# A change to a kernel

A Trainium2 kernel in raw Bass. Each change is traced through the code before it is run; then its result is given, and at the end why.

## The inputs

From the reference program:

~~~python
D_MODEL = 2048
BATCH = 1
SEQ = 256
DEPTH = 1
HEAD_DIM = 128
N_HEADS = D_MODEL // HEAD_DIM
MIX_W = N_HEADS * HEAD_DIM
A_HEADS = 3 * N_HEADS // 8
C_HEADS = N_HEADS // 4
B_HEADS = N_HEADS - A_HEADS - C_HEADS
A_W = A_HEADS * HEAD_DIM
B_W = B_HEADS * HEAD_DIM
C_W = C_HEADS * HEAD_DIM
DIL_PATTERNS = ((128, 1), (512, 4), (2048, 16))
BAND_BLK = 128
NSA_KV = 2
NSA_GROUP = B_HEADS // NSA_KV
KV_W = NSA_KV * HEAD_DIM
CMP_LEN = 32
CMP_STRIDE = 16
SLC_LEN = 64
SLC_TOPN = 8
NSA_WINDOW = 512
FORCE = 1e4
MOBA_BLK = 256
MOBA_TOPK = 3
GATHER_QBLK = 16
REL_BUCKETS = 32
REL_MAX_DIST = 1024
PEER_HEADS = 8
PEER_NKEYS = 128
PEER_EXPERTS = PEER_NKEYS * PEER_NKEYS
PEER_DQ = 256
PEER_TOPK = 16
PEER_TOKBLK = 128
PLE_DIM = 256
EPS = 1e-6
PROJ_SPLITS = (A_W, A_W, A_W, B_W, KV_W, KV_W, KV_W, KV_W, KV_W, KV_W, 3 * B_HEADS, C_W, C_W, C_W)
PROJ_COLS = sum(PROJ_SPLITS)
PROJ_BOUNDS = tuple(int(c) for c in np.cumsum(PROJ_SPLITS)[:-1])
_drawn_inputs = setup_inputs
def setup_inputs(seed: int = 0) -> dict:
    key = jax.random.key(seed)
    k = jax.random.split(key, 20)
    f32 = jnp.float32
    def nrm(kk, shape, scale):
        return jax.random.normal(kk, shape, f32) * scale
    return {
        'x': nrm(k[0], (BATCH, SEQ, D_MODEL), 1.0),
        'p': nrm(k[1], (DEPTH, BATCH, SEQ, PLE_DIM), 1.0),
        'ln_mix': 1.0 + nrm(k[2], (DEPTH, D_MODEL), 0.02),
        'w_in': nrm(k[3], (DEPTH, D_MODEL, PROJ_COLS), D_MODEL ** -0.5),
        'cmp_wk': nrm(k[4], (DEPTH, CMP_LEN, HEAD_DIM, HEAD_DIM), (CMP_LEN * HEAD_DIM) ** -0.5),
        'cmp_wv': nrm(k[5], (DEPTH, CMP_LEN, HEAD_DIM, HEAD_DIM), (CMP_LEN * HEAD_DIM) ** -0.5),
        'cmp_pos': nrm(k[6], (DEPTH, CMP_LEN, HEAD_DIM), 0.1),
        'out_norm': 1.0 + nrm(k[7], (DEPTH, MIX_W), 0.02),
        'w_out': nrm(k[8], (DEPTH, MIX_W, D_MODEL), MIX_W ** -0.5),
        'rel_bias': nrm(k[9], (REL_BUCKETS, N_HEADS), 0.5),
        'ln_ffn': 1.0 + nrm(k[10], (DEPTH, D_MODEL), 0.02),
        'peer_wq': nrm(k[11], (DEPTH, D_MODEL, PEER_HEADS * PEER_DQ), D_MODEL ** -0.5),
        'peer_keys': nrm(k[12], (DEPTH, PEER_HEADS, 2, PEER_NKEYS, PEER_DQ // 2), (PEER_DQ // 2) ** -0.5),
        'peer_u': nrm(k[13], (DEPTH, PEER_EXPERTS, D_MODEL), D_MODEL ** -0.5),
        'peer_v': nrm(k[14], (DEPTH, PEER_EXPERTS, D_MODEL), PEER_HEADS ** -0.5),
        'ln_ple': 1.0 + nrm(k[15], (DEPTH, D_MODEL), 0.02),
        'ple_gate': nrm(k[16], (DEPTH, D_MODEL, D_MODEL), D_MODEL ** -0.5),
        'ple_proj': nrm(k[17], (DEPTH, PLE_DIM, D_MODEL), PLE_DIM ** -0.5),
        'ln_final': 1.0 + nrm(k[18], (D_MODEL,), 0.02),
    }
def setup_inputs(seed=0):
    import zlib
    import numpy as np
    out = dict(_drawn_inputs(seed))
    spreads = {}
    factors = {'out_norm': 2.83, 'ln_ffn': 8.617, 'ln_ple': 64.0, 'ln_final': 8.126}
    for name, (base, spread) in spreads.items():
        noise = np.random.default_rng([zlib.crc32(name.encode()), seed]).standard_normal(out[name].shape)
        drawn = base * np.exp(spread * noise) if base else spread * noise
        out[name] = __import__('jax').numpy.asarray(drawn.astype(out[name].dtype))
    for name, factor in factors.items():
        out[name] = (out[name] * factor).astype(out[name].dtype)
    return out
~~~

## The kernel

This version passes the check below. Parts that the changes do not touch are left out, as marked.

~~~python
import math
import numpy as np
import concourse.bass as bass
from concourse import mybir
SEQ, D, HD = 256, 2048, 128
P = 128
TT = SEQ // P
KT = D // P
A_H, B_H, C_H, KV = 6, 6, 4, 2
NH = A_H + B_H + C_H
GROUP = B_H // KV
GATES = 3 * B_H
CMP_LEN, CMP_STRIDE = 32, 16
NCMP = (SEQ - CMP_LEN) // CMP_STRIDE + 1
# ... lines 15 to 17 left out
BUCKETS, MAX_DIST = 32, 1024
EPS = 1e-6
# ... lines 20 to 22 left out
QA, KA, VA = 0, A_H, 2 * A_H
QB = 3 * A_H
KC, VC = QB + B_H, QB + B_H + KV
KS, VS, KW, VW = VC + KV, VC + 2 * KV, VC + 3 * KV, VC + 4 * KV
QC = VW + KV
KCC, VCC = QC + C_H, QC + 2 * C_H
UNITS = VCC + C_H
GATE_COL = QC * P
V_GROUPS = {u // 2 for u in (*range(VA, VA + A_H), *range(VS, VS + KV), *range(VW, VW + KV), *range(VCC, VCC + C_H))}
IN_ORDER = [KC // 2, VC // 2, *range(QB // 2, KC // 2), KS // 2, VS // 2, KW // 2, VW // 2,
            *[(u + 2 * n) // 2 for n in range(A_H // 2) for u in (QA, KA, VA)],
            QC // 2, KCC // 2, QC // 2 + 1, KCC // 2 + 1, VCC // 2, VCC // 2 + 1]
AT_GROUP = {g: n for n, g in enumerate(IN_ORDER)}
Q_UNIT = [*range(QA, QA + A_H), *range(QB, QB + B_H), *range(QC, QC + C_H)]
SQ_UNIT = [*range(KA, KA + A_H), *range(KS, KS + B_H), *range(KCC, KCC + C_H)]
CHUNK_K, CHUNK_C = 8, 256
XP, XK = 4, 4
WQ_K, WQ_RING = 8, 4
WQ_PER = KT // WQ_K
RING = 4
# ... lines 43 to 51 left out
TOKB = 4
RLEN = 384
# ... lines 54 to 81 left out
class Steps:
    def __init__(self, eng, sem):
        self.eng, self.sem, self.n, self.base = eng, sem, 0, 0
    def did(self, ins):
        ins.then_inc(self.sem, 1)
        self.n += 1
    def wait(self):
        self.eng.wait_ge(self.sem, self.base + self.n)
    def wait_apart(self):
        self.wait()
        self.eng.nop(nofuse=True)
    def enter(self, turn, per_turn):
        self.before, self.per_turn = self.n, per_turn
# ... lines 95 to 98 left out
def build(nc, x, p, ln_mix, w_in, cmp_wk, cmp_wv, cmp_pos, out_norm, w_out, rel_bias, ln_ffn,
# ... lines 100 to 104 left out
    def at(name, offset, shape, dt=fp32):
        return nc.alloc_sbuf_tensor_at(name, shape, dt, offset=base + offset)
    def placer(start):
        cursor = [start]
        def place(name, shape, dt=fp32):
            o = cursor[0]
            cursor[0] += -(-int(np.prod(shape[1:])) * size[dt] // 32) * 32
            return at(name, o, shape, dt)
        return place, cursor
    KB = 1024
# ... lines 115 to 123 stand in the diff
    raw = [at(f"raw{r}", (40 + 8 * r) * KB, [P, CHUNK_K, CHUNK_C]) for r in range(RING)]
    whi = [at(f"whi{b}", (72 + 8 * b) * KB, [P, CHUNK_K, CHUNK_C], f32r) for b in range(2)]
    wlo = [at(f"wlo{b}", (88 + 8 * b) * KB, [P, CHUNK_K, CHUNK_C], f32r) for b in range(2)]
    xthi = at("xthi", 104 * KB, [P, KT, SEQ], f32r)
    xtlo = at("xtlo", 120 * KB, [P, KT, SEQ], f32r)
    pr = at("pr", 136 * KB, [P, UNITS, SEQ])
    o_att = 0
    sc = [at(f"sc{b}", o_att + b * 1536, [P, RLEN]) for b in range(2)]
    pb = [at(f"pb{b}", o_att + 3072 + b * 1536, [P, RLEN]) for b in range(3)]
    gatest = at("gatest", o_att + 3072, [GATES, SEQ])
    pts = [at(f"pts{b}", o_att + 7680 + b * 1536, [P, RLEN]) for b in range(2)]
    wcmp = [at("wk_cmp", 136 * KB, [P, CMP_LEN, HD]), at("wv_cmp", 172 * KB, [P, CMP_LEN, HD])]
    orms = at("orms", 184 * KB, [P, 3, SEQ])
    wqraw = [at(f"wqraw{r}", (40, 48, 56, 152)[r] * KB, [P, WQ_K, CHUNK_C]) for r in range(WQ_RING)]
# ... lines 138 to 173 left out
    tabl = place("tabl", [BUCKETS + 2, NH + RLEN])
# ... lines 175 to 192 left out
    ident = place("ident", [P, P])
    ones = place("ones", [P, P])
    posn = at("posn", 200 * KB + 1024, [CMP_LEN, HD])
    ongn = at("ongn", 200 * KB + 1536, [NH, HD])
    gainn = at("gainn", 200 * KB + 2048, [2 * KT, HD])
# ... lines 198 to 212 left out
    rstd = place("rstd", [P, TT])
# ... lines 214 to 225 left out
    gmix = place("gmix", [P, KT])
# ... lines 227 to 231 left out
    bank = [banks[:, b, :] for b in range(8)]
    X_BANKS = [(4, 8), (0, 4)]
    iotap = bank[2][:, 0:NKEYS]
    v_blocks = [slice(sum(VCOLS[:b]), sum(VCOLS[:b + 1])) for b in range(VBLK)]
    xps = [banks[:, a:b, :].rearrange("p b c -> p (b c)") for a, b in X_BANKS]
    rsmall = nc.dram_tensor("bias_of_heads", (1, NH * RLEN), fp32, kind="Internal").ap()
    rdram = nc.dram_tensor("bias_by_distance", (P, NH * RLEN), fp32, kind="Internal").ap()
    ppdram = nc.dram_tensor("p_projected", (P, TT, D), fp32, kind="Internal").ap()
    def sem(name):
        return nc.alloc_semaphore(name)
# ... lines 242 to 249 stand in the diff
    norms = ["mix", "ffn", "ple", "fin"]
    norm_sq = {n: sem(f"{n}_squared") for n in norms[:3]}
    norm_root = {n: sem(f"{n}_root") for n in norms[:3]}
    norm_done = {n: sem(f"{n}_normed") for n in norms}
    tr_done = {n: sem(f"{n}_transposed") for n in norms[1:3]}
    tr_hi = {n: sem(f"{n}_xthi") for n in norms[:3]}
    tr_lo = {n: sem(f"{n}_xtlo") for n in ("mix", "ple")}
    stages = ["in", "out", "wq", "gate"]
    landed = [sem(f"weights_landed{r}") for r in range(RING)]
    hi_ready = {s: sem(f"{s}_whi") for s in stages if s != "wq"}
    lo_ready = {s: sem(f"{s}_wlo") for s in stages if s != "wq"}
    mm_done = {s: sem(f"{s}_products") for s in stages}
    evac = {s: sem(f"{s}_evacuated") for s in stages}
    NG = {"in": UNITS * P // CHUNK_C, "out": D // CHUNK_C, "wq": D // CHUNK_C, "gate": D // CHUNK_C}
    TURNS_BEFORE = {s: sum(NG[t] // 2 for t in stages[:n]) for n, s in enumerate(stages)}
    small_tr, small_sb = sem("small_transposed"), sem("small_copied")
    r_mm, r_sb, r_out, bias_in = sem("r_mm"), sem("r_sb"), sem("r_out"), sem("bias_in")
    r_small = sem("r_small")
    gate_hi, gate_lo, gate_mm, gate_sig = sem("gate_hi"), sem("gate_lo"), sem("gate_mm"), sem("gate_sig")
    gate_tr, gate_sb, cmp_tr = sem("gates_transposed"), sem("gates_copied"), sem("cmp_values_transposed")
    xcmp_ready, cmp_mm, cmp_sb = sem("xcmp_ready"), sem("cmp_mm"), sem("cmp_sb")
# ... lines 271 to 300 left out
    CALLS = calls()
# ... lines 302 to 306 left out
    GATE_AT, GATE_TR_AT, CMP_AT, CMP_TR_AT = 3, 5, (12, 13, 15, 17), (18, 19)
# ... lines 308 to 329 left out
    WIDE_BANKS = {"out": [(0, 1), (4, 5)], "gate": [(0, 1), (3, 4)]}
    def wide(chunk_tile):
        return chunk_tile[:, :, :].rearrange("p (a b) c -> p a (b c)", b=2)
    def group_sum(stage, g):
        n, h = divmod(g, 2)
        if n < WIDE_TURNS:
            a = WIDE_BANKS[stage][n % 2][0]
            return banks[:, a:a + TT, h * CHUNK_C:(h + 1) * CHUNK_C]
        return bank[WIDE_BANKS[stage][n % 2][h]][:, :].rearrange("p (t c) -> p t c", t=TT)
    def products_for(g):
        return RING * (g // 2 + 1) if g // 2 < WIDE_TURNS else 2 * g + 2
    def weights_of(stage):
        return {"in": w_in, "out": w_out, "gate": ple_gate}[stage]
    block = nc.Block()
# ... lines 344 to 352 stand in the diff
                wide_view = w[0].rearrange("(h k q) c -> q h k c", q=P, k=CHUNK_K // 2)
                def turn(i, peeled, narrow=False):
                    for r in range(RING):
                        if not peeled:
                            sp.wait_ge(lo_ready[stage], i * RING + r - RING + 1)
                        elif after:
                            sp.wait_ge(lo_ready[after], 2 * NG[after] - RING + r + 1)
                        col = (2 * i + r // 2) * CHUNK_C
                        if stage == "gate" and not peeled:
                            sp.nop(nofuse=True)
                        if narrow:
                            sp.dma_start(raw[r][:, :, :], view[:, r % 2, :, bass.ds(col, CHUNK_C)])\
                                .then_inc(landed[r], 16)
                        else:
                            sp.dma_start(wide(raw[r]), wide_view[:, r, :, bass.ds(2 * i * CHUNK_C, 2 * CHUNK_C)])\
                                .then_inc(landed[r], 16)
# ... lines 369 to 375 left out
                for i in range(1, ngroups // 2):
                    turn(i, False, narrow=i >= WIDE_TURNS)
            for n in range(IN_CHUNKS):
                g, half, r = IN_ORDER[n // 2], n % 2, n % RING
                if n >= RING:
# ... lines 381 to 388 stand in the diff
                if n in CMP_LOAD_AT:
                    kv, part = divmod(CMP_LOAD_AT.index(n), 2)
                    ls = slice(part * CMP_LEN // 2, (part + 1) * CMP_LEN // 2)
                    if kv == 1 and part == 0:
                        sp.wait_ge(gate_mm, 1)
# ... lines 394 to 401 left out
            sp.dma_start(gain[:, :], ln_ffn[0:1, :].partition_broadcast(P)).then_inc(gain_in, 16)
# ... lines 403 to 407 left out
            for j in range(WQ_PER * NG["wq"]):
                slot = j % WQ_RING
                if j < WQ_RING:
                    sp.wait_ge(lo_ready["out"], 2 * NG["out"] - RING + j + 1)
                if j >= WQ_RING:
                    sp.wait_ge(mm_done["wq"], j - WQ_RING + 1)
                if j == WQ_RING + 2:
                    sp.wait_ge(norm_done["ffn"], 1 + 4 * TT)
                    pproj_load(1)
                sp.dma_start(wqraw[slot][:, :, :], wq_packed[:, j, :, :]).then_inc(landed[slot], 16)
            sp.wait_ge(norm_done["ffn"], 1 + 4 * TT)
            sp.wait_ge(mm_done["wq"], WQ_PER * NG["wq"])
# ... lines 420 to 440 left out
            sp.dma_start(gain[:, :], ln_final[None, :].partition_broadcast(P)).then_inc(gain_in, 16)
# ... lines 442 to 448 left out
        def _(pool):
            pool.memset(ident[:, :], 0.0).then_inc(pool_step, 1)
            pool.memset(valid[:, :], 1.0).then_inc(pool_step, 1)
            pool.memset(ones[:, :], 1.0).then_inc(const_ready, 1)
            pool.iota(iota[:, :], [[1, NKEYS]], base=0, channel_multiplier=0,
                      allow_small_or_imprecise_dtypes=True).then_inc(const_ready, 1)
            pool.wait_ge(pool_step, 2)
            pool.affine_select(out=ident[:, :], in_=ident[:, :], compare_op=ALU.not_equal, fill=1.0, base=0,
                               pattern=[[-1, P]], channel_multiplier=1).then_inc(const_ready, 1)
            pool.affine_select(out=valid[:, :], in_=valid[:, :], compare_op=ALU.is_ge, fill=0.0,
                               base=-(CMP_LEN - 1), pattern=[[0, 1]], channel_multiplier=1).then_inc(const_ready, 1)
            pool.dma_start(tabl[:, NH:], table[:, NH:]).then_inc(small_in, 16)
            pool.dma_start(tabl[BUCKETS:, 0:NH], table[BUCKETS:, 0:NH]).then_inc(small_in, 16)
            pool.dma_start(tabl[0:BUCKETS, 0:NH], rel_bias).then_inc(small_in, 16)
# ... lines 463 to 561 left out
            pool.wait_ge(mm_done["out"], 2 * NG["out"])
# ... lines 563 to 568 left out
            pool.wait_ge(mm_done["wq"], WQ_PER * NG["wq"])
# ... lines 570 to 596 left out
            def weigh_hots(i, m):
# ... lines 598 to 600 left out
                pool.tensor_tensor(hot2[1][m][:, :, :], hot2[1][m][:, :, :],
                                   tsl[1][:, 2, bass.ds(TOKB * q, TOKB)][:, :, None].broadcast_to([P, TOKB, NKEYS]),
                                   ALU.mult).then_inc(weighted, 1)
# ... lines 604 to 620 left out
            pool.wait_ge(gain_in, 48)
            for g in range(NG["gate"] - 1):
                pool.wait_ge(ple_added, g + 1)
                cols = slice(g * CHUNK_C, (g + 1) * CHUNK_C)
                pool.tensor_tensor(xn[:, :, cols], hres[:, :, cols],
                                   gain[:, None, cols].broadcast_to([P, TT, CHUNK_C]), ALU.mult).then_inc(gained, 1)
# ... lines 627 to 634 stand in the diff
                    act.wait_ge(mm_done[stage], RING * turn + r - 1)
                act.copy(whi[r % 2][:, :, :], raw[r][:, :, :]).then_inc(hi_ready[stage], 1)
            def run(stage, take, presplit=0, beside_first=None, beside=None, after_splits=None):
                def turn(i, peeled, last=False):
                    if not peeled or presplit < 1:
                        split_hi(stage, i, 0, peeled)
                    if not peeled and take:
                        take(2 * i - 1, 1)
                    if not peeled or presplit < 2:
                        split_hi(stage, i, 1, peeled)
# ... lines 645 to 648 left out
                    split_hi(stage, i, 2, peeled)
                    if take:
                        take(2 * i, 0)
                    split_hi(stage, i, 3, peeled)
                turns = NG[stage] // 2
                turn(0, True)
                with act.Fori(1, turns - 1) as i:
                    turn(i, False)
                turn(turns - 1, False, last=True)
                if after_splits:
# ... lines 659 to 690 stand in the diff
                act.wait_ge(s_biased, 2 * c + 2)
                if c >= 3:
                    act.wait_ge(s_pt, c - 2)
                for tt, cols in ((0, slice(0, w0)), (1, slice(w0, w))):
                    act.activation(pb[c % 3][:, cols], sc[c % 2][:, cols], ACT.Exp, bias=negmax[c % 2][:, tt:tt + 1],
                                   accum_out=zsum[c % 2][:, tt:tt + 1]).then_inc(s_prob, 1)
            def copy_pt(c):
# ... lines 698 to 700 left out
                rows_, w = (P, RLEN) if CALLS[c][5] == "full" else (NCMP, SEQ)
                act.copy(pts[c % 2][0:rows_, 0:w], bank[4][0:rows_, 0:w]).then_inc(s_pts, 1)
            def head_out(c):
                h = LAST[c]
                act.wait_ge(s_pv, c + 1)
                act.copy(pr[:, Q_UNIT[h], :], bank[6 + HEAD_ORD[h] % 2][:, 0:SEQ]).then_inc(s_ot, 1)
                if not A_H <= h < A_H + B_H:
                    square(h)
            def square(h):
                act.wait_ge(s_ot, HEAD_ORD[h] + 1)
                act.activation(pr[:, SQ_UNIT[h], :], pr[:, Q_UNIT[h], :], ACT.Square).then_inc(g_sq, 1)
            def group_root(n):
                m = Y_ORDER.index(n)
                act.wait_ge(g_root, m + 1)
                act.activation(orms[:, n, :], orms[:, n, :], ACT.Sqrt).then_inc(g_rstd, 1)
            def y_high(n):
                m = Y_ORDER.index(n)
# ... lines 718 to 735 stand in the diff
                    copy_pt(CALL_AT[j - 1])
                if j == SQUARE_B_AT:
                    for h in range(*GROUPS[2]):
                        square(h)
                if j - 2 in CALL_AT and CALL_AT[j - 2] in LAST:
# ... lines 741 to 744 left out
            act.wait_ge(mm_done["in"], IN_CHUNKS)
            y_high(2)
            split_hi("out", 0, 1, True)
            group_root(1)
            split_hi("out", 0, 2, True)
            y_high(1)
            def rows_hi(g):
                act.wait_ge(tr_done["ffn"], g + 1)
                for u in range(2):
                    k = 2 * g + u
                    act.activation(xf[:, k, :], bank[2 + g % 2][:, u * SEQ:(u + 1) * SEQ], ACT.Copy,
                                   scale=gaint[:, 0, k:k + 1]).then_inc(tr_hi["ffn"], 1)
            def row_squares(g):
                act.wait_ge(evac["out"], g + 1)
                if g >= 4:
                    act.wait_ge(norm_sq["ffn"], TT * (g - 3))
                cols = slice(g * CHUNK_C, (g + 1) * CHUNK_C)
                for tt in range(TT):
                    act.activation(fsq[g % 4][:, tt, :], hres[:, tt, cols], ACT.Square,
                                   accum_out=ssqs[:, tt, g:g + 1]).then_inc(norm_sq["ffn"], 1)
# ... lines 765 to 782 left out
            def take_queries(g):
                act.wait_ge(mm_done["wq"], WQ_PER * (g + 1))
                if g >= 4:
                    act.wait_ge(sc_mm, g - 3)
                act.copy(qt[:, g % 4, :, :], bank[g % 2][:, :].rearrange("p (u t) -> p u t", u=2)).then_inc(evac["wq"], 1)
            def take_scores(g):
                act.wait_ge(sc_mm, g + 1)
                for tt in range(TT):
                    act.activation(scores[:, tt * PEER_H + g, :, :],
                                   bank[2 + g % 2][:, 2 * tt * NKEYS:2 * (tt + 1) * NKEYS].rearrange("p (c k) -> p c k", c=2),
                                   ACT.Copy, scale=rstd[:, tt:tt + 1]).then_inc(sc_sb, 1)
# ... lines 794 to 804 left out
            def copy_x(tt):
                act.copy(xps[tt][:, :], xn[:, tt, :]).then_inc(x_copied, 1)
            def copy_first_x():
                act.wait_ge(kt_sb, 4)
                act.wait_ge(norm_done["ffn"], 1 + 4)
# ... lines 810 to 865 left out
            def tile0_hots(q, m, peeled):
# ... lines 867 to 879 left out
                for a in range(TOKB):
                    act.activation(h[1][:, a, :], h[1][:, a, :], ACT.Copy,
                                   scale=tsl[0][:, 2, bass.ds(TOKB * q + a, 1)]).then_inc(hot_ready, 1)
# ... lines 883 to 912 left out
            def v_halves(i, r, peeled=False):
# ... lines 914 to 923 left out
                act.copy(vhi[r % 2][:, :], vraw[r % VRING][:, :]).then_inc(vhi_ready, 1)
# ... lines 925 to 933 left out
            for n, blk in enumerate(T_BLOCKS):
                for j in range(2):
                    act.wait_ge(tr_done["ple"], 2 * n + j + 1)
                    for u in range(2):
                        k = 4 * blk + 2 * j + u
                        act.activation(xthi[:, k, :], bank[T_BANKS[n % 2][j]][:, u * SEQ:(u + 1) * SEQ], ACT.Copy,
                                       scale=gaint[:, 1, k:k + 1]).then_inc(tr_hi["ple"], 1)
            act.wait_ge(v_used, TT * SLOTS)
            act.wait_ge(sums_added, TT * VBLK)
            for tt in range(TT):
                act.activation(squares[:, tt, :], hres[:, tt, :], ACT.Square, accum_out=ssq[:, tt:tt + 1])\
                    .then_inc(norm_sq["ple"], 1)
            act.wait_ge(norm_root["ple"], 1)
            act.activation(rstd[:, :], ssq[:, :], ACT.Sqrt).then_inc(norm_root["ple"], 1)
            act.wait_ge(norm_done["ple"], 1)
# ... lines 949 to 953 left out
            def sigmoid_out(group, parity):
                act.wait_ge(mm_done["gate"], products_for(group))
# ... lines 956 to 958 left out
                for tt in range(TT):
                    cols = slice(tt * CHUNK_C, (tt + 1) * CHUNK_C)
                    act.activation(sig[parity][:, cols], group_sum("gate", group)[:, tt, :], ACT.Sigmoid, scale=rstd[:, tt:tt + 1])\
                        .then_inc(evac["gate"], 1)
# ... lines 963 to 971 left out
            act.activation(zsum[0][:, 0:1], ones[:, 0:1], ACT.Sqrt)
# ... lines 973 to 975 left out
            act.activation(rstd[:, :], ssq[:, :], ACT.Sqrt).then_inc(fin_root, 1)
            act.wait_ge(norm_done["fin"], 1)
            act.wait_ge(gained, NG["gate"] - 1)
            for tt in range(TT):
                act.mul(xn[:, tt, 0:D // 2], xn[:, tt, 0:D // 2], rstd[:, tt:tt + 1]).then_inc(fin_done[0], 1)
        @block.vector
        def _(dve):
            st = Steps(dve, dve_step)
            def norm_piece(name, b):
# ... lines 985 to 1026 stand in the diff
                dve.tensor_copy(ongt[:, :], bank[6][:, CMP_LEN:CMP_LEN + NH]).then_inc(small_sb, 1)
                dve.tensor_copy(gaint[:, :, :], bank[6][:, CMP_LEN + NH:CMP_LEN + NH + 2 * KT]
                                .rearrange("p (n k) -> p n k", n=2)).then_inc(small_sb, 1)
                dve.wait_ge(r_mm, 1)
                dve.tensor_copy(rvec[:, :], bank[7][0:NH, 0:RLEN]).then_inc(r_sb, 1)
                dve.wait_ge(gate_hi, 1)
                dve.tensor_tensor(wglo[:, :, :], wg[:, :, :], wghi[:, :, :].bitcast(fp32), ALU.subtract)\
                    .then_inc(gate_lo, 1)
            def in_lo(n):
                dve.wait_ge(hi_ready["in"], n + 1)
                dve.tensor_tensor(wlo[n % 2][:, :, :], raw[n % RING][:, :, :], whi[n % 2][:, :, :].bitcast(fp32),
                                  ALU.subtract).then_inc(lo_ready["in"], 1)
            def biased(c):
# ... lines 1040 to 1053 left out
                st.wait()
# ... lines 1055 to 1057 left out
            def normalise(c):
# ... lines 1059 to 1062 left out
                st.wait()
                if gate is not None:
                    st.did(dve.tensor_tensor(r[:, :], r[:, :], gates[:, :, gate], ALU.mult))
                    st.wait()
                if kind == "cmp":
                    st.did(dve.tensor_tensor(r[:, 0:1], r[:, 0:1], valid[:, :], ALU.mult))
                    st.wait()
# ... lines 1070 to 1081 left out
            def scale_heads(n):
                st.wait()
                for h in range(*GROUPS[n]):
                    o = pr[:, Q_UNIT[h], :]
                    dve.scalar_tensor_tensor(out=o, in0=o, scalar=ongt[:, h:h + 1], in1=orms[:, n, :],
                                             op0=ALU.mult, op1=ALU.mult).then_inc(y_ready, 1)
            def y_both(n):
                a, b = GROUPS[n]
                dve.wait_ge(mm_done["in"], IN_CHUNKS)
                dve.wait_ge(y_ready, sum(GROUPS[k][1] - GROUPS[k][0] for k in Y_ORDER[:Y_ORDER.index(n) + 1]))
                st.did(dve.tensor_copy(xthi[:, a:b, :], heads(n, Q_UNIT)))
                st.wait()
                dve.tensor_tensor(xtlo[:, a:b, :], heads(n, Q_UNIT), xthi[:, a:b, :].bitcast(fp32),
                                  ALU.subtract).then_inc(y_lo, 1)
            def y_low(n):
                a, b = GROUPS[n]
                dve.wait_ge(y_hi, (2, 1).index(n) + 1)
                dve.tensor_tensor(xtlo[:, a:b, :], heads(n, Q_UNIT), xthi[:, a:b, :].bitcast(fp32),
                                  ALU.subtract).then_inc(y_lo, 1)
            def out_lo(j):
# ... lines 1102 to 1116 stand in the diff
                    normalise(CALL_AT[j])
                if j == GATE_TR_AT:
                    dve.wait_ge(gate_tr, 1)
                    dve.tensor_copy(gates[:, :, :], bank[7][:, SEQ:SEQ + TT * GATES].rearrange("p (t g) -> p t g", t=TT))\
                        .then_inc(gate_sb, 1)
                    dve.wait_ge(gate_sb, 1)
                if j == CMP_AT[-1]:
                    dve.wait_ge(cmp_mm, 1)
# ... lines 1125 to 1150 left out
            def add_mixer(group, parity):
                dve.wait_ge(mm_done["out"], products_for(group))
# ... lines 1153 to 1155 left out
                dve.tensor_tensor(hres[:, :, cols], hres[:, :, cols],
                                  group_sum("out", group), ALU.add).then_inc(evac["out"], 1)
# ... lines 1158 to 1363 left out
            def add_ple(group, parity):
# ... lines 1365 to 1368 left out
                st.wait()
                dve.tensor_tensor(hres[:, :, cols], hres[:, :, cols], g, ALU.add).then_inc(ple_added, 1)
            def run_gate():
                stage = "gate"
                def split_lo(i, r):
                    dve.wait_ge(hi_ready[stage], RING * i + r + 1)
                    dve.tensor_tensor(wlo[r % 2][:, :, :], raw[r][:, :, :], whi[r % 2][:, :, :].bitcast(fp32),
                                      ALU.subtract).then_inc(lo_ready[stage], 1)
                dve.wait_ge(lo_ready[stage], 1)
# ... lines 1378 to 1392 left out
            st.wait()
            dve.tensor_scalar(ssq[:, :], ssq[:, :], 1.0 / D, EPS, ALU.mult, ALU.add).then_inc(fin_root, 1)
            dve.wait_ge(fin_root, 2)
            dve.reciprocal(rstd[:, :], rstd[:, :]).then_inc(norm_done["fin"], 1)
            dve.wait_ge(norm_done["fin"], 1)
            dve.wait_ge(gained, NG["gate"] - 1)
            for tt in range(TT):
                early, late = slice(D // 2, D - CHUNK_C), slice(D - CHUNK_C, D)
                dve.scalar_tensor_tensor(out=xn[:, tt, late], in0=hres[:, tt, late], scalar=rstd[:, tt:tt + 1],
                                         in1=gain[:, late], op0=ALU.mult, op1=ALU.mult).then_inc(fin_done[1], 1)
# ... lines 1403 to 1405 left out
        def _(pe):
            def wide_chunk(stage, i, r):
                pe.wait_ge(lo_ready[stage], RING * i + r + 1)
                if stage == "gate" and i == 0 and r == RING // 2:
                    pe.wait_ge(tr_lo["ple"], KT)
                if r == 0 and i >= 2:
                    pe.wait_ge(evac[stage], 2 * (i - 1) * (TT if stage == "gate" else 1))
# ... lines 1413 to 1422 left out
                last.then_inc(mm_done[stage], 1)
            def chunk(stage, i, r):
                acc = bank[WIDE_BANKS[stage][i % 2][r // 2]]
                pe.wait_ge(lo_ready[stage], RING * i + r + 1)
                if r == 0:
                    pe.wait_ge(evac[stage], 2 * (i - 1) * (TT if stage == "gate" else 1))
                for k in range(CHUNK_K):
                    kk = r % 2 * CHUNK_K + k
                    for u in range(2):
                        cols = slice(u * P, (u + 1) * P)
                        start = r % 2 == 0 and k == 0 and u == 0
                        stop = r % 2 == 1 and k == CHUNK_K - 1
                        hi, lo = whi[r % 2], wlo[r % 2]
                        dst = acc[:, u * SEQ:(u + 1) * SEQ]
                        parts = [(xthi[:, kk, cols], hi[:, k, :]), (xthi[:, kk, cols], lo[:, k, :]),
                                 (xtlo[:, kk, cols], hi[:, k, :])]
                        for n, (a, b) in enumerate(parts):
# ... lines 1440 to 1465 stand in the diff
                    pe.wait_ge(evac["in"], n - 1)
                for k in range(CHUNK_K):
# ... lines 1468 to 1475 stand in the diff
                            parts = [(xthi[:, kk, cols], hi[:, k, :]), (xthi[:, kk, cols], lo[:, k, :]),
                                     (xtlo[:, kk, cols], hi[:, k, :])]
                        else:
                            parts = [(hi[:, k, cols], xthi[:, kk, :]), (hi[:, k, cols], xtlo[:, kk, :]),
                                     (lo[:, k, cols], xthi[:, kk, :])]
                        for m, (a, b) in enumerate(parts):
                            last = pe.matmul(acc[:, u * SEQ:(u + 1) * SEQ], a, b,
                                             start=half == 0 and k == 0 and u == 0 and m == 0,
                                             stop=half == 1 and k == CHUNK_K - 1 and m == 2, skip_group_check=True)
                last.then_inc(mm_done["in"], 1)
            def gate_products():
# ... lines 1487 to 1492 left out
                last.then_inc(gate_mm, 1)
            def transpose_gates():
                pe.wait_ge(gate_sig, 1)
# ... lines 1496 to 1499 left out
            def compress(part):
# ... lines 1501 to 1509 left out
                if part == CMP_PARTS - 1:
                    last.then_inc(cmp_mm, 1)
# ... lines 1512 to 1522 left out
            def projected(*units):
                pe.wait_ge(evac["in"], max(AT_GROUP[u // 2] for u in units) + 1)
            def add_squares(n, h):
                a, b = GROUPS[n]
                if h > a and (n == 2 or n == 0 and h < a + 4):
                    return
                if n != 1 and h == a:
                    pe.wait_ge(sq_added, Y_ORDER.index(n) + 1)
                else:
                    pe.wait_ge(g_sq, HEAD_ORD[h] + 1)
                if h == a and n != 2:
                    pe.wait_ge(g_root, Y_ORDER.index(n))
                last = pe.matmul(bank[5][:, 0:SEQ], ones[:, :], pr[:, SQ_UNIT[h], :], start=h == a, stop=n == 2 or h == b - 1)
                if n == 2 or h == b - 1:
                    last.then_inc(g_sum, 1)
# ... lines 1538 to 1567 left out
            def values(c):
# ... lines 1569 to 1578 left out
                if kind == "full":
                    pe.matmul(dst[:, 0:SEQ], pr[:, v, 0:P], pt[:, 0:SEQ], start=first, stop=False,
                              skip_group_check=True)
                    last = pe.matmul(dst[:, P:SEQ], pr[:, v, P:SEQ], pt[:, SEQ:RLEN], start=False, stop=final,
                                     skip_group_check=True)
                else:
                    pe.matmul(dst[:, 0:P], vcm[0:NCMP0, v, :], pt[0:NCMP0, 0:P], start=False, stop=False,
                              skip_group_check=True)
                    last = pe.matmul(dst[:, P:SEQ], vcm[0:NCMP, v, :], pt[0:NCMP, P:SEQ], start=False, stop=final,
                                     skip_group_check=True)
                last.then_inc(s_pv, 1)
# ... lines 1590 to 1597 stand in the diff
                    compress(CMP_AT.index(j))
                if j == CMP_TR_AT[0]:
                    transpose_compressed()
                if j == CMP_TR_AT[1]:
                    transpose_compressed_values()
                if j in CALL_AT:
# ... lines 1604 to 1616 left out
            pe.wait_ge(evac["in"], NG["in"])
            pe.wait_ge(y_lo, 1)
            def transpose_rows(g):
                pe.wait_ge(evac["out"], g + 1)
                if g >= 2:
                    pe.wait_ge(tr_hi["ffn"], 2 * (g - 1))
# ... lines 1623 to 1648 left out
            def key_scores(g):
                pe.wait_ge(evac["wq"], g + 1)
# ... lines 1651 to 1660 left out
            for g in range(NG["wq"]):
                acc = bank[g % 2]
                for r in range(WQ_PER):
                    slot = (WQ_PER * g + r) % WQ_RING
                    pe.wait_ge(landed[slot], 16 * (TURNS_BEFORE["wq"] + g // 2 + 1))
                    if g == 0 and r == 0:
                        pe.wait_ge(evac["out"], NG["out"])
                    if g >= 2 and r == 0:
                        pe.wait_ge(evac["wq"], g - 1)
# ... lines 1670 to 1809 left out
~~~

## The check

Each version is built for the chip and then run in the instruction-level simulator with its race detector on. The run must end, and the outputs must be finite and agree with the reference within bounds. A version can fail by a data race, a semaphore race, a deadlock, NaN or inf, wrong values, a read of memory that it has not written, or a refusal by the build. The simulator fills memory that was never written with NaN and refuses most reads of bytes that still belong to an earlier tile. The race detector takes semaphore waits and drains, with what follows from them, as order. Queue order serves between TensorE's matmuls and transposes, except in the row-tile case below; on another engine it does not order a compute instruction's write after an earlier compute instruction's read, whatever the distance. It also counts as data races, when nothing orders them, two engines on one PSUM bank and 32-partition quadrant, reads included; two matmuls from different row tiles of one tiling mode into one bank and quadrant; and two Pool instructions in which different Q7 cores both read or both write the same 16 partitions, the cores being counted from each operand's start partition. A wait on an engine's compute instruction covers its earlier compute instructions. Most reads of SBUF or PSUM bytes last written under another tensor's name are refused, padding included.

## Change 1, to the kernel above

~~~diff
--- before.py
+++ after.py
@@ -115,9 +115,8 @@
     hres = at("hres", 0, [P, TT, D])
     xn = at("xn", 16 * KB, [P, TT, D])
     xraw = at("xraw", 0, [P, KT, SEQ])
-    xnt = at("xnt", 16 * KB, [P, KT, SEQ])
     xsq = at("xsq", 136 * KB, [P, KT, SEQ])
-    rstdb = at("rstdb", 184 * KB, [P, SEQ])
+    rstdb = at("rstdb", 187 * KB, [P, SEQ])
     xpart = at("xpart", 186 * KB, [P, XP, XK // 2, SEQ])
     gain = at("gain", 32 * KB, [P, D])
     bias = at("bias", 16 * KB, [P, NH, RLEN])
@@ -242,8 +241,9 @@
     dve_step, pool_step = sem("dve_step"), sem("pool_step")
     const_ready = sem("const_ready")
     xt_in = [sem(f"x_transposed_in{p}") for p in range(XP)]
-    xt_ss, half_lo = sem("xt_square_sums"), sem("first_half_low")
-    xt_part = sem("xt_square_parts")
+    xt_ss, half_hi, half_lo = sem("xt_square_sums"), sem("first_halves_high"), sem("first_halves_low")
+    half_in = [sem(f"first_half_in{n}") for n in range(2)]
+    xt_part, rstd_tr, gate_scaled = sem("xt_square_parts"), sem("rstd_transposed"), sem("gates_scaled")
     x_in, small_in, keys_in = sem("x_in"), sem("small_in"), sem("keys_in")
     wg_in, wcmp_in, pproj_in = sem("wg_in"), sem("wcmp_in"), sem("pproj_in")
     gain_in = sem("gain_in")
@@ -344,9 +344,13 @@
     with block:
         @block.sync
         def _(sp):
+            sp.dma_start(gmix[:, :], gmix_in).then_inc(gain_in, 16)
             for c in range(XP):
                 sp.dma_start(xraw[:, c * XK:(c + 1) * XK, :], xt[:, c * XK:(c + 1) * XK, :]).then_inc(xt_in[c], 16)
-            sp.dma_start(gmix[:, :], gmix_in).then_inc(gain_in, 16)
+                n, h = divmod(c, 2)
+                col = IN_ORDER[n // 2] * CHUNK_C
+                sp.dma_start(raw[n][:, h * XK:(h + 1) * XK, :], w_in[0, c * XK * P:(c + 1) * XK * P, col:col + CHUNK_C]
+                             .rearrange("(k q) c -> q k c", q=P)).then_inc(landed[n] if h else half_in[n], 16)
             def stream(stage, ngroups, after=None, between=None):
                 w = weights_of(stage)
                 view = w[0].rearrange("(h k q) c -> q h k c", q=P, k=CHUNK_K)
@@ -381,8 +385,9 @@
                     sp.wait_ge(lo_ready["in"], n - RING + 1)
                 col = g * CHUNK_C + (GATES if g >= QC // 2 else 0)
                 rows_ = slice(half * CHUNK_K * P, (half + 1) * CHUNK_K * P)
-                sp.dma_start(raw[r][:, :, :], w_in[0, rows_, col:col + CHUNK_C].rearrange("(k q) c -> q k c", q=P))\
-                    .then_inc(landed[r], 16)
+                if n >= 2:
+                    sp.dma_start(raw[r][:, :, :], w_in[0, rows_, col:col + CHUNK_C].rearrange("(k q) c -> q k c", q=P))\
+                        .then_inc(landed[r], 16)
                 if n == 1:
                     sp.dma_start(wg[:, :, :], w_in[0, :, GATE_COL:GATE_COL + GATES].rearrange("(k q) c -> q k c", q=P))\
                         .then_inc(wg_in, 16)
@@ -627,8 +632,15 @@
         @block.scalar
         def _(act):
             def take_hi(c):
-                act.wait_ge(norm_done["mix"], c + 1)
-                act.copy(xthi[:, c * XK:(c + 1) * XK, :], xnt[:, c * XK:(c + 1) * XK, :]).then_inc(tr_hi["mix"], 1)
+                act.wait_ge(xt_in[c], 16)
+                for k in range(c * XK, (c + 1) * XK):
+                    last = act.activation(xthi[:, k, :], xraw[:, k, :], ACT.Copy, scale=gmix[:, k:k + 1])
+                last.then_inc(tr_hi["mix"], 1)
+            def half_high(c):
+                n, h = divmod(c, 2)
+                act.wait_ge(landed[n] if h else half_in[n], 16)
+                ks = slice(h * XK, (h + 1) * XK)
+                act.copy(whi[n][:, ks, :], raw[n][:, ks, :]).then_inc(hi_ready["in"] if h else half_hi, 1)
             def split_hi(stage, turn, r, peeled):
                 act.wait_ge(landed[r], 16 * (TURNS_BEFORE[stage] + turn + 1))
                 if not (peeled and r < 2):
@@ -659,32 +671,30 @@
                     after_splits()
                 if take:
                     take(2 * turns - 1, 1)
+            act.wait_ge(gain_in, 16)
             for c in range(XP):
-                act.wait_ge(xt_in[c], 16)
-                act.activation(xsq[:, c * XK:(c + 1) * XK, :], xraw[:, c * XK:(c + 1) * XK, :], ACT.Square)\
-                    .then_inc(norm_sq["mix"], 1)
-            act.wait_ge(norm_root["mix"], 1)
-            act.activation(rstdb[:, :], rstdb[:, :], ACT.Sqrt).then_inc(norm_root["mix"], 1)
-            split_hi("in", 0, 0, True)
-            take_hi(0)
-            take_hi(1)
-            split_hi("in", 0, 1, True)
-            take_hi(2)
-            take_hi(3)
+                take_hi(c)
+                half_high(c)
+            def square_x():
+                for c in range(XP):
+                    act.activation(xsq[:, c * XK:(c + 1) * XK, :], xraw[:, c * XK:(c + 1) * XK, :], ACT.Square)\
+                        .then_inc(norm_sq["mix"], 1)
+            def root_x():
+                act.wait_ge(norm_root["mix"], 1)
+                act.activation(rstdb[:, :], rstdb[:, :], ACT.Sqrt).then_inc(norm_root["mix"], 1)
             def gate_weights_hi():
                 act.wait_ge(wg_in, 16)
                 act.copy(wghi[:, :, :], wg[:, :, :]).then_inc(gate_hi, 1)
             def take(n):
                 g, acc = IN_ORDER[n], bank[n % 2]
                 act.wait_ge(mm_done["in"], 2 * n + 2)
-                if n == AT_GROUP[QA // 2]:
-                    act.wait_ge(cmp_mm, 1)
-                if g in V_GROUPS:
-                    act.copy(pr[:, 2 * g:2 * g + 2, :].rearrange("p u (t c) -> p t u c", t=TT),
-                             acc[:, :].rearrange("p (t u c) -> p t u c", t=TT, u=2)).then_inc(evac["in"], 1)
-                else:
-                    act.copy(pr[:, 2 * g:2 * g + 2, :], acc[:, :].rearrange("p (u t) -> p u t", u=2))\
-                        .then_inc(evac["in"], 1)
+                act.wait_ge(evac["in"], n)
+                act.wait_ge(rstd_tr, 2)
+                for t in range(TT):
+                    last = act.activation(pr[:, 2 * g:2 * g + 2, t * P:(t + 1) * P],
+                                          acc[:, t * 2 * P:(t + 1) * 2 * P].rearrange("p (u c) -> p u c", u=2),
+                                          ACT.Copy, scale=rstd[:, t:t + 1])
+                last.then_inc(evac["in"], 1)
             def exps(c):
                 w = RLEN if CALLS[c][5] == "full" else NCMP0 + NCMP
                 w0 = P if CALLS[c][5] == "full" else NCMP0
@@ -718,18 +728,22 @@
                 a, b = GROUPS[n]
                 act.wait_ge(y_ready, sum(GROUPS[k][1] - GROUPS[k][0] for k in Y_ORDER[:m + 1]))
                 act.copy(xthi[:, a:b, :], heads(n, Q_UNIT)).then_inc(y_hi, 1)
-            gate_weights_hi()
             for j in range(IN_CHUNKS + 1):
-                if j % 2:
+                if j % 2 and IN_ORDER[j // 2] in V_GROUPS:
                     take(j // 2)
+                if j == 2:
+                    root_x()
                 if j + 2 < IN_CHUNKS:
                     split_hi("in", (j + 2) // RING, (j + 2) % RING, False)
+                if j == 0:
+                    square_x()
+                    gate_weights_hi()
                 if j + 2 == IN_CHUNKS:
                     act.wait_ge(mm_done["in"], IN_CHUNKS - 1)
                     split_hi("out", 0, 0, True)
                 if j == GATE_AT:
-                    act.wait_ge(gate_mm, 1)
-                    act.activation(gatest[:, :], bank[7][0:GATES, 0:SEQ], ACT.Sigmoid).then_inc(gate_sig, 1)
+                    act.wait_ge(gate_scaled, 1)
+                    act.activation(gatest[:, :], gatest[:, :], ACT.Sigmoid).then_inc(gate_sig, 1)
                 if j in CALL_AT:
                     exps(CALL_AT[j])
                 if j - 1 in CALL_AT:
@@ -985,42 +999,48 @@
                 tt, cols = b // 4, slice(b % 4 * 512, (b % 4 + 1) * 512)
                 dve.scalar_tensor_tensor(out=xn[:, tt, cols], in0=hres[:, tt, cols], scalar=rstd[:, tt:tt + 1],
                                          in1=gain[:, cols], op0=ALU.mult, op1=ALU.mult).then_inc(norm_done[name], 1)
-            def scale_xt(c):
-                for k in range(c * XK, (c + 1) * XK):
-                    last = dve.scalar_tensor_tensor(out=xnt[:, k, :], in0=xraw[:, k, :], scalar=gmix[:, k:k + 1],
-                                                    in1=rstdb[:, :], op0=ALU.mult, op1=ALU.mult)
-                last.then_inc(norm_done["mix"], 1)
             def take_lo(c):
                 dve.wait_ge(tr_hi["mix"], c + 1)
-                ks = slice(c * XK, (c + 1) * XK)
-                dve.tensor_tensor(xtlo[:, ks, :], xnt[:, ks, :], xthi[:, ks, :].bitcast(fp32), ALU.subtract)\
-                    .then_inc(tr_lo["mix"], 1)
-            def chunk_lo(r, ks, done):
-                dve.wait_ge(hi_ready["in"], r + 1)
-                dve.tensor_tensor(wlo[r][:, ks, :], raw[r][:, ks, :], whi[r][:, ks, :].bitcast(fp32), ALU.subtract)\
-                    .then_inc(done, 1)
+                for k in range(c * XK, (c + 1) * XK):
+                    last = dve.scalar_tensor_tensor(out=xtlo[:, k, :], in0=xraw[:, k, :], scalar=gmix[:, k:k + 1],
+                                                    in1=xthi[:, k, :].bitcast(fp32), op0=ALU.mult, op1=ALU.subtract)
+                last.then_inc(tr_lo["mix"], 1)
+            def half_low(c):
+                n, h = divmod(c, 2)
+                dve.wait_ge(hi_ready["in"] if h else half_hi, n + 1)
+                ks = slice(h * XK, (h + 1) * XK)
+                dve.tensor_tensor(wlo[n][:, ks, :], raw[n][:, ks, :], whi[n][:, ks, :].bitcast(fp32), ALU.subtract)\
+                    .then_inc(lo_ready["in"] if h else half_lo, 1)
+            dve.wait_ge(gain_in, 16)
             for c in range(XP):
-                dve.wait_ge(norm_sq["mix"], c + 1)
-                a, b = xsq[:, c * XK:c * XK + XK // 2, :], xsq[:, c * XK + XK // 2:(c + 1) * XK, :]
-                dve.tensor_tensor(xpart[:, c, :, :], a, b, ALU.add).then_inc(xt_part, 1)
-            dve.wait_ge(xt_ss, 1)
-            dve.tensor_scalar(rstdb[:, :], bank[5][:, 0:SEQ], 1.0 / D, EPS, ALU.mult, ALU.add)\
-                .then_inc(norm_root["mix"], 1)
-            dve.wait_ge(norm_root["mix"], 2)
-            st.did(dve.reciprocal(rstdb[:, :], rstdb[:, :]))
-            dve.wait_ge(gain_in, 16)
-            st.wait()
-            scale_xt(0)
-            chunk_lo(0, slice(0, XK), half_lo)
-            take_lo(0)
-            chunk_lo(0, slice(XK, CHUNK_K), lo_ready["in"])
-            scale_xt(1)
-            take_lo(1)
-            scale_xt(2)
-            take_lo(2)
-            chunk_lo(1, slice(0, CHUNK_K), lo_ready["in"])
-            scale_xt(3)
-            take_lo(3)
+                take_lo(c)
+                half_low(c)
+            def add_squares():
+                for c in range(XP):
+                    dve.wait_ge(norm_sq["mix"], c + 1)
+                    a, b = xsq[:, c * XK:c * XK + XK // 2, :], xsq[:, c * XK + XK // 2:(c + 1) * XK, :]
+                    st.did(dve.tensor_tensor(xpart[:, c, :, :], a, b, ALU.add))
+                for n in (2, 1):
+                    st.wait()
+                    st.did(dve.tensor_tensor(xpart[:, 0:n, :, :], xpart[:, 0:n, :, :], xpart[:, n:2 * n, :, :], ALU.add))
+                st.wait()
+                dve.tensor_tensor(xpart[:, 0, 0, :], xpart[:, 0, 0, :], xpart[:, 0, 1, :], ALU.add).then_inc(xt_part, 1)
+            def root_x():
+                dve.wait_ge(xt_ss, 1)
+                dve.tensor_scalar(rstdb[:, :], bank[5][:, 0:SEQ], 1.0 / D, EPS, ALU.mult, ALU.add)\
+                    .then_inc(norm_root["mix"], 1)
+                dve.wait_ge(norm_root["mix"], 2)
+                dve.reciprocal(rstdb[:, :], rstdb[:, :]).then_inc(norm_done["mix"], 1)
+                dve.wait_ge(norm_done["mix"], 1)
+            def take_scaled(n):
+                g, acc = IN_ORDER[n], bank[n % 2]
+                dve.wait_ge(mm_done["in"], 2 * n + 2)
+                if n:
+                    dve.wait_ge(evac["in"], n)
+                if n == AT_GROUP[QA // 2]:
+                    dve.wait_ge(cmp_mm, 1)
+                dve.tensor_tensor(pr[:, 2 * g:2 * g + 2, :], acc[:, :].rearrange("p (u t) -> p u t", u=2),
+                                  rstdb[:, None, :].broadcast_to([P, 2, SEQ]), ALU.mult).then_inc(evac["in"], 1)
             def small_copies():
                 dve.wait_ge(small_tr, 3)
                 dve.tensor_copy(post[:, :], bank[6][:, 0:CMP_LEN]).then_inc(small_sb, 1)
@@ -1102,15 +1122,28 @@
                 dve.wait_ge(hi_ready["out"], j + 1)
                 dve.tensor_tensor(wlo[j % 2][:, :, :], raw[j % RING][:, :, :], whi[j % 2][:, :, :].bitcast(fp32),
                                   ALU.subtract).then_inc(lo_ready["out"], 1)
-            small_copies()
             dve.wait_ge(const_ready, 4)
             for j in range(IN_CHUNKS):
+                if j == 2:
+                    root_x()
+                    take_scaled(0)
+                if j % 2 and j >= 3 and IN_ORDER[j // 2] not in V_GROUPS:
+                    take_scaled(j // 2)
                 if j in CALL_AT:
                     if CALL_AT[j] == 0:
                         dve.wait_ge(bias_in, 32)
                     biased(CALL_AT[j])
                 if j + 2 < IN_CHUNKS:
                     in_lo(j + 2)
+                if j == 0:
+                    small_copies()
+                    add_squares()
+                if j == GATE_AT:
+                    dve.wait_ge(gate_mm, 1)
+                    dve.tensor_tensor(gatest[:, :], bank[7][0:GATES, 0:SEQ], rstdb[0:GATES, :], ALU.mult)\
+                        .then_inc(gate_scaled, 1)
+                    dve.wait_ge(rstd_tr, 1)
+                    dve.tensor_copy(rstd[:, :], bank[5][:, SEQ:SEQ + TT * P:P]).then_inc(rstd_tr, 1)
                 if j + 2 == IN_CHUNKS:
                     out_lo(0)
                 if j in CALL_AT:
@@ -1440,26 +1473,27 @@
                             last = pe.matmul(dst, a, b, start=start and n == 0, stop=stop and n == 2,
                                              skip_group_check=True)
                 last.then_inc(mm_done[stage], 1)
-            pe.wait_ge(const_ready, 4)
-            for c in range(XP):
-                pe.wait_ge(xt_part, c + 1)
-                for h in range(XK // 2):
-                    last = pe.matmul(bank[5][:, 0:SEQ], ones[:, :], xpart[:, c, h, :], start=c == 0 and h == 0,
-                                     stop=c == XP - 1 and h == XK // 2 - 1)
-            last.then_inc(xt_ss, 1)
-            for n in range(8):
-                pe.matmul(bank[4][:, 0:SEQ], ones[:, :], xpart[:, n % XP, n // XP, :], start=True, stop=True)
-            pe.wait_ge(small_in, 112)
-            pe.transpose(bank[6][:, 0:CMP_LEN], posn[:, :], ident[0:CMP_LEN, 0:CMP_LEN]).then_inc(small_tr, 1)
-            pe.transpose(bank[6][:, CMP_LEN:CMP_LEN + NH], ongn[:, :], ident[0:NH, 0:NH]).then_inc(small_tr, 1)
-            pe.transpose(bank[6][:, CMP_LEN + NH:CMP_LEN + NH + 2 * KT], gainn[:, :], ident[0:2 * KT, 0:2 * KT])\
-                .then_inc(small_tr, 1)
-            pe.matmul(bank[7][0:NH, 0:RLEN], tabl[:, 0:NH], tabl[:, NH:], start=True, stop=True).then_inc(r_mm, 1)
+            def sum_squares():
+                pe.wait_ge(xt_part, 1)
+                pe.matmul(bank[5][:, 0:SEQ], ones[:, :], xpart[:, 0, 0, :], start=True, stop=True).then_inc(xt_ss, 1)
+            def turn_rstd():
+                pe.wait_ge(norm_done["mix"], 1)
+                for tt in range(TT):
+                    last = pe.transpose(bank[5][:, SEQ + tt * P:SEQ + (tt + 1) * P], rstdb[:, tt * P:(tt + 1) * P], ident[:, :])
+                last.then_inc(rstd_tr, 1)
+            def small_products():
+                pe.wait_ge(const_ready, 4)
+                pe.wait_ge(small_in, 112)
+                pe.transpose(bank[6][:, 0:CMP_LEN], posn[:, :], ident[0:CMP_LEN, 0:CMP_LEN]).then_inc(small_tr, 1)
+                pe.transpose(bank[6][:, CMP_LEN:CMP_LEN + NH], ongn[:, :], ident[0:NH, 0:NH]).then_inc(small_tr, 1)
+                pe.transpose(bank[6][:, CMP_LEN + NH:CMP_LEN + NH + 2 * KT], gainn[:, :], ident[0:2 * KT, 0:2 * KT])\
+                    .then_inc(small_tr, 1)
+                pe.matmul(bank[7][0:NH, 0:RLEN], tabl[:, 0:NH], tabl[:, NH:], start=True, stop=True).then_inc(r_mm, 1)
             def in_chunk(j):
                 n, half = j // 2, j % 2
                 g, acc, hi, lo = IN_ORDER[n], bank[n % 2], whi[j % 2], wlo[j % 2]
-                if j == 0:
-                    pe.wait_ge(half_lo, 1)
+                if j < 2:
+                    pe.wait_ge(half_lo, j + 1)
                 else:
                     pe.wait_ge(lo_ready["in"], j + 1)
                 if half == 0 and n >= 2:
@@ -1468,8 +1502,10 @@
                     kk = half * CHUNK_K + k
                     if j < 2 and k % XK == 0:
                         pe.wait_ge(tr_lo["mix"], kk // XK + 1)
-                    if j == 0 and k == XK:
-                        pe.wait_ge(lo_ready["in"], 1)
+                    if j < 2 and k == XK:
+                        pe.wait_ge(lo_ready["in"], j + 1)
+                    if j == 2 and k == XK:
+                        sum_squares()
                     for u in range(2):
                         cols = slice(u * P, (u + 1) * P)
                         if g in V_GROUPS:
@@ -1590,8 +1626,11 @@
             for j in range(IN_CHUNKS + 1):
                 if j < IN_CHUNKS:
                     in_chunk(j)
+                if j == 0:
+                    small_products()
                 if j == GATE_AT:
                     gate_products()
+                    turn_rstd()
                 if j == GATE_TR_AT:
                     transpose_gates()
                 if j in CMP_AT:
~~~

### Trace

Step 1. The diff in order.
- SBUF map: `xnt` goes; `rstdb` moves from 184 KB to 187 KB.
- Semaphores: new `half_hi`, `half_in[2]`, `rstd_tr`, `gate_scaled`.
- SP: `gmix` loads first. The first two weight chunks arrive in halves beside `xraw`, on `half_in[n]` and `landed[n]`. The main loop loads only `n >= 2`.
- ACT start: `take_hi` scales `xraw` by `gmix` into `xthi`; `half_high` fills `whi[0..1]`. `square_x` and `root_x` move into the chunk loop.
- ACT `take`: only V groups, scaled by `rstd[:, t]`. The gate sigmoid works in place on `gatest`.
- DVE: new `take_lo`, `half_low`, tree `add_squares`, `root_x`, `take_scaled` (multiplies by `rstdb`), a gate scaling, and a copy of bank 5 columns to `rstd`.
- PE: `sum_squares` inside chunk 2, `turn_rstd` into bank 5 columns 256 to 511, `small_products` after chunk 0.

Step 2. Start-up counts. For c=0..3, `divmod(c, 2)` gives (0,0), (0,1), (1,0), (1,1). Rows `c*XK*P` are 0, 512, 1024, 1536; chunk 1 is the second K half of the same group, so `n=1` needs rows 1024 to 2047. These match. `landed[0]` and `landed[1]` each gain 16, as `split_hi` for turn 1 expects (32). `hi_ready["in"]` reaches 2 after c=3, `half_hi` reaches 2, and `half_low` waits n+1 on each. PE waits `half_lo` at j+1, then `lo_ready["in"]` at j+1 when k=4.

Step 3. Does the new order of waits close a circle?
- ACT at j=0 does `split_hi` of chunk 2 (chunk 0 products needed), then `square_x`, then `gate_weights_hi`.
- DVE at j=0 does `in_lo(2)`, then `small_copies`, which needs `small_tr` 3 and `r_mm` (PE after chunk 0) and `gate_hi`, then `add_squares`.
- PE chunk 2 stops at k=4 for `xt_part`. DVE at j=1 needs `hi_ready` 4, which ACT gives after chunk 1's products.
- At j=2 DVE waits `xt_ss`, PE supplies it in chunk 2, and ACT's `root_x` answers `norm_root` 1 with 2.
- At j=3 DVE waits `gate_mm` and `rstd_tr` 1, which PE issues after chunk 3. Chunk 3 needs `lo_ready` 4, given at DVE j=1.

No cycle appears in the printed lines.

Step 4. The squares tree. `xpart` is [P,4,2,256], 8 KB, 186 to 194 KB. Trip n=2 adds blocks 2:4 into 0:2, trip n=1 adds 1:2 into 0:1, each after `st.wait()`. The last add reads `xpart[:, 0, 1, :]`, which is 187 to 188 KB, exactly `rstdb`'s new home. Can the first write of `rstdb` race with it? The add increments `xt_part`, PE waits for that, then increments `xt_ss`, and DVE's `root_x` waits `xt_ss`. The overlap at this time is ordered.

Step 5. Bank 5. `sum_squares` writes columns 0 to 255 and DVE reads after `xt_ss`. `turn_rstd` waits `norm_done["mix"]`, after that read. DVE's copy of columns 256 and 384 waits `rstd_tr` 1 and raises it to 2; ACT's V takes wait for 2. Each transposed column holds the root per token in partition order. Scaling by token after the product equals scaling before it, for both layouts: tokens on the free axis use `rstdb`, tokens on partitions use `rstd`.

Step 6. New operands. `take_scaled` reads one PSUM input and one SBUF input, within the Trainium skill's limit of one PSUM tensor input ("PSUM — Partial Sum Buffer"). The gate product reads `bank[7]` and `rstdb[0:GATES]`, also legal. `gatest` at 3 KB lies under `xraw`. ACT's reads of `xraw` are ordered by `norm_sq`; DVE's reads end in `tr_lo`, which PE waits for before `mm_done`.

Step 7. How long must `rstdb` live? Formerly it died once `xnt` was scaled. Now every non-V group reads it. IN_ORDER begins 12, 13, 9, 10, 11, 14, 15, 16, 17, then the A groups from index 9, with QC and KCC groups last. V groups 15 and 17 sit at indices 6 and 8. So DVE reads `rstdb` at j = 2, 3, 5, 7, 9, 11, 15, 19 and on to the C groups, up to index 21 at j=43. What else writes 187 to 188 KB in that span?

Step 8. `wcmp` holds `at("wv_cmp", 172 * KB, [P, CMP_LEN, HD])`: 32 × 128 × 4 = 16384 bytes, so 172 KB to 188 KB. `pr` ends at 136 + 48 = 184 KB and `orms` at 187 KB. The new address clears both, but the last 1 KB of `wv_cmp`, rows l=30 and 31, is `rstdb` byte for byte. The load splits by `part`: part 1 is `ls` 16 to 32, 180 to 188 KB. Thus the fourth compression load overwrites `rstdb`.

Step 9. Is that load ordered with the reads? Its printed guards are `gate_mm` 1 (on part 0, same SP queue) and, for position n, `lo_ready["in"]` n - 3. The exact `CMP_LOAD_AT` is left out. `lo_ready` n-3 comes from `in_lo(n-4)`, at DVE j = n-6. The last compression part runs on PE after chunk 17. For the `take_scaled(7)` read at j=15 to be before the DMA by semaphore, `lo_ready` 18 is required, so n ≥ 21, later than a load feeding chunk 17 would sensibly be put. With n in the teens, `take_scaled(7)` waits only `mm_done` 16 and `evac` 7, and SP never waits on that read. Where no wait covers the DMA, DMA write and DVE read are unordered: a data race.

Step 10. Could a late load avoid failure altogether? `take_scaled(9)` at j=19 waits `cmp_mm` 1, which follows the compression of part 3 and thus the load. It reads `rstdb` bytes last written under `wv_cmp`. That read is refused on every schedule, and the values would be compression weights in place of reciprocal roots. No position of the load escapes, since the compression ends before j=19.

Step 11. Other places. `wk_cmp` at 136 KB covers `xsq`, now read at DVE j=0; a load at n ≥ 7 is ordered by `lo_ready` 4, and the real position is left out. The wait guarding the `x` load into `hres` over `xraw` is left out too. The `cmp_mm` wait moved to `take_scaled(9)`, which is the first writer over `wk_cmp`; V group takes that follow wait `evac`, which covers it.

Step 12. Weighing. The overlap of `rstdb` with `wv_cmp` is certain from printed addresses. The foreign read at j=19 is certain. The unordered DMA write against the earlier `take_scaled` reads is met before it for any load position that prefetches. The forecast is a failure first reported as a data race on 187 to 188 KB, with the refused read of another tensor's bytes as the second candidate.

Verdict before the run: it fails with a data race (chance of passing: 4 in 100).

### Result

The version failed with a data race.

~~~text
RaceCondition: Single-core race (core 0)
READ(rstdb_53) without proper synchronization with prior op WRITE(wv_cmp_77) that updates wcmp_in to 64, but this READ only waited on wcmp_in >= 16.
Prior Instruction I-251 :  SP DMACopy out=[dt.float32@wv_cmp_77_set+2048:[[4096, 128], [128, 16], [1, 128]]] in=[dt.float32@cmp_wv_dram_set+262144:[[512, 32], [16384, 16], [1, 512]]] queue=qSPDynamicHW mode=Copy oob_is_err=True cce_op=AluOpType.bypass single_packet=False dst_dge_shape=(262144, 4, 512, 16, 1048576, 32, 0, 1) ant_dge_precooked=False  update:S[wcmp_in]+=16
Current Instruction I-4771 : DVE TensorTensor wait:S[in_evacuated]>=4 out=[dt.float32@pr_67_set+5632:[[12288, 128], [1, 512]]] in=[dt.float32@banks_set:[[4096, 128], [1, 512]], dt.float32@rstdb_53_set:[[256, 128], [0, 2], [1, 256]]] op=AluOpType.mult  update:S[in_evacuated]++1
~~~

## Trying a fix

Steps 8 to 10 found it: I-251 writes rows 16 to 31 of `wv_cmp`, raising `wcmp_in` to 64, across `rstdb` at 187 KB. I-4771 writes `pr` element 5632, unit 22, so it is `take_scaled(4)` at j=9, earlier than the j=15 read named there.

~~~diff
--- before.py
+++ after.py
@@ -117,5 +117,6 @@
     xraw = at("xraw", 0, [P, KT, SEQ])
     xsq = at("xsq", 136 * KB, [P, KT, SEQ])
-    rstdb = at("rstdb", 187 * KB, [P, SEQ])
+    rstdb = at("rstdb", 153 * KB, [P, SEQ])
+    rstdb_late = at("rstdb_late", 187 * KB, [P, SEQ])
     xpart = at("xpart", 186 * KB, [P, XP, XK // 2, SEQ])
     gain = at("gain", 32 * KB, [P, D])
@@ -1040,6 +1041,9 @@
                 if n == AT_GROUP[QA // 2]:
                     dve.wait_ge(cmp_mm, 1)
+                    st.did(dve.tensor_copy(rstdb_late[:, :], rstdb[:, :]))
+                    st.wait()
+                root = rstdb if n < AT_GROUP[QA // 2] else rstdb_late
                 dve.tensor_tensor(pr[:, 2 * g:2 * g + 2, :], acc[:, :].rearrange("p (u t) -> p u t", u=2),
-                                  rstdb[:, None, :].broadcast_to([P, 2, SEQ]), ALU.mult).then_inc(evac["in"], 1)
+                                  root[:, None, :].broadcast_to([P, 2, SEQ]), ALU.mult).then_inc(evac["in"], 1)
             def small_copies():
                 dve.wait_ge(small_tr, 3)
~~~

`rstdb` at 153 KB lies in unit 17 of `pr`, clear of `xsq` and both `wcmp` tiles. Only `take(17)` writes that unit, after `evac["in"]` 17 has covered the copy. The copy to 187 KB follows `cmp_mm`, when `wv_cmp` is dead, and `st.wait()` orders its readers. A left-out tile at 153 KB, a later left-out writer at 187 KB, or a second fault in the unseen lines remains the main risk; passing is somewhat more likely than not. Chance of passing: 60 in 100.

The patched version failed with a data race.

~~~text
RaceCondition: Single-core race (core 0)
WRITE(rstdb_53) without proper synchronization with prior op READ(rvec_154) that updates r_small to 16, but this WRITE only waited on r_small >= 0. The prior op is SDMA packets on SWDGE queue 0 (qPoolDynamic) engines 0,1,2,3,4,5,6,7,8,9,10,11,12,13,14,15 (#7 on engine 0).
Prior Instruction I-563 :  PL DMACopy wait:S[r_sb]>=1 out=[dt.float32@bias_of_heads_set:[[384, 16], [1, 384]]] in=[dt.float32@rvec_154_set:[[384, 16], [1, 384]]] queue=qPoolDynamic mode=Copy oob_is_err=True cce_op=AluOpType.bypass single_packet=False ant_dge_precooked=False  update:S[r_small]+=16
[cut]
~~~

### A second try, on top of the first

The first fault no longer shows; the first patch made this one, since 153 KB is not free: `rvec`, whose address is left out, overlaps the moved `rstdb`. The message is cut after the prior instruction. DVE copies `bank[7]` into `rvec` in `small_copies` at j=0 and raises `r_sb`. Pool's I-563 waits for that and copies `rvec` to `bias_of_heads`, adding 16 to `r_small`. At j=2 `root_x` writes `rstdb` after `xt_ss` only, and no printed wait there follows the DMA's read. A repair can put the first write of `rstdb` after `r_small` 16. That count also covers DVE's own write of `rvec`, which the DMA followed. Waiting in `root_x` needs no further address whose tenants are left out.

~~~diff
--- before.py
+++ after.py
@@ -1028,4 +1028,5 @@
                 dve.tensor_tensor(xpart[:, 0, 0, :], xpart[:, 0, 0, :], xpart[:, 0, 1, :], ALU.add).then_inc(xt_part, 1)
             def root_x():
+                dve.wait_ge(r_small, 16)
                 dve.wait_ge(xt_ss, 1)
                 dve.tensor_scalar(rstdb[:, :], bank[5][:, 0:SEQ], 1.0 / D, EPS, ALU.mult, ALU.add)\
~~~

The full count of 16 says that the DMA has read `rvec`, so the write of `rstdb` is ordered. The DMA needs only `r_sb`, which DVE raises at j=0, so the new wait likely closes no circle unless left-out Pool lines before it wait for later work. Another left-out tile around 153 KB, still read after j=2, or a later user of 187 KB could yet fail. These unseen tenants keep the odds near even. Chance of passing: 56 in 100.

The patched version passed the check.

The run bears out both patches together: the early root at 153 KB, the late copy at 187 KB and the `r_small` wait pass; the patched version was not run on a chip. That 153 KB was free was a guess at left-out lines, which the second run refuted. Other tenants of 153 KB and 187 KB and some of the Pool lines before I-563 are still not printed, so that they do no harm rests on the passing run. The patch cures the fault and keeps the change. It costs one more DVE copy and holds `root_x` behind a Pool DMA, an overlap given up because of the chosen address.

## Why change 1 failed

In the check, only semaphore waits and drains order a DMA write against a DVE read. In the passing kernel `rstdb` at 184 KB also lay under `wv_cmp`, but its last reader, `scale_xt`, came before the last products of chunk 1, and `sp.wait_ge(gate_mm, 1)` held the load behind those. Change 1 reads `rstdb` long after that wait is met, so the longer life made the fault, at 184 KB as at 187 KB.

The second fault's rule: a compute engine's write over bytes that a DMA reads must be ordered after that read. By the Trainium skill's "DMA: Bandwidth & Descriptors" only the semaphore's full count says that all the data has landed, and so has been read.

On a chip the load could land before a multiply of the first failing version, and its `take_scaled(9)`, after `cmp_mm`, would likely multiply by compression weights (not run).

The trace in hindsight. Step 8 decided it, with step 7's lifetime of `rstdb`; both hold on these points. One detail of step 7 is false: `IN_ORDER` ends with the two VCC groups, which are V groups, not with the QC and KCC groups. The last read of `rstdb` by a take is still index 21 at j = 43, so nothing rests on it.

Step 9 worked with the read at j = 15; the message names an earlier one, at j = 9, which steps 7 and 12 include. Step 9's n ≥ 21 recounts; for j = 9 the same sum gives n ≥ 15. The load's position stays left out, but the result shows that it did not order the j = 9 read.

Step 10's refused read is a second fault of the same overlap, never reached by a run. In the patched version the reads from j = 19 on take `rstdb_late`, which is written after `cmp_mm`. Step 11's doubts on `xsq` and the `x` load rested on left-out lines; the patched version, with both unchanged, met no fault there in the simulator.

To carry over. When a change keeps reading a buffer at a fixed address long after its former last use, list every tensor whose byte range covers it, and check each write to them against the new last read, not the old one. Do the same for any address that a repair moves it to, and count a DMA still reading there as a user.
